# A change to a kernel

A Trainium2 kernel in raw Bass. Each change is traced through the code before it is run; then its result is given, and at the end why.

## The inputs

From the reference program:

~~~python
D_MODEL = 1024
BATCH = 1
SEQ = 1024
DEPTH = 1
DEC_BATCH = 8
DEC_SEQ = 8
PAST_LEN = 1024
PAGE_SIZE = 128
MIX_W = D_MODEL
ATTN_W = MIX_W // 2
POOL_W = MIX_W - ATTN_W
HEAD_DIM = 64
N_HEADS = ATTN_W // HEAD_DIM
N_KV_HEADS = 2
HEADS_PER_KV = N_HEADS // N_KV_HEADS
SCALE = HEAD_DIM ** -0.5
ROT_DIM = HEAD_DIM // 4
ROPE_THETA = 500000.0
CMP_LEN = 32
CMP_STRIDE = 16
CMP_HID = HEAD_DIM
SEL_BLOCK = 64
SEL_TOPN = 16
WINDOW = 512
Q_BLOCK = 128
FORCE_BONUS = 1000.0
POOL_WINDOWS = (2, 4, 8, 16)
N_POOL_GROUPS = len(POOL_WINDOWS)
POOL_CH = POOL_W // N_POOL_GROUPS
POOL_HIST = max(POOL_WINDOWS) - 1
N_MEM = 256
MEM_HEADS = 4
MEM_HEAD_DIM = 128
MEM_W = MEM_HEADS * MEM_HEAD_DIM
D_FF = 4 * D_MODEL
EPS = 1e-6
KV_W = 2 * N_KV_HEADS * HEAD_DIM
IN_SPLITS = (ATTN_W, ATTN_W + KV_W, ATTN_W + 2 * KV_W, ATTN_W + 3 * KV_W, ATTN_W + 3 * KV_W + 3 * N_HEADS)
N_IN = ATTN_W + 3 * KV_W + 3 * N_HEADS + POOL_W
kernel_name = 'nsa_pool_hybrid_decode_step'
~~~

The reference program's inputs, by name, type and shape:

~~~text
x_prompt: float32 [1, 1024, 1024]
x_sample: float32 [8, 8, 1024]
cache_cmp_kv: float32 [1, 80, 128, 2, 2, 64]
cache_sel_kv: float32 [1, 80, 128, 2, 2, 64]
cache_win_kv: float32 [1, 8, 512, 2, 2, 64]
state_pool: float32 [1, 8, 15, 512]
cache_mem_kv: float32 [1, 8, 256, 2, 4, 128]
page_table: int32 [8, 8]
mem_prompt: float32 [1, 256, 1024]
w_in: float32 [1, 1024, 1816]
pe_cmp: float32 [1, 2, 32, 64]
w_cmp1: float32 [1, 2, 2048, 64]
w_cmp2: float32 [1, 2, 64, 64]
w_pool: float32 [1, 4, 128, 128]
g_attn_out: float32 [1, 512]
pool_scale: float32 [1, 512]
w_out: float32 [1, 1024, 1024]
g_norm1: float32 [1, 1024]
g_norm2: float32 [1, 1024]
g_mem: float32 [1, 1024]
w_mq: float32 [1, 1024, 512]
w_mkv: float32 [1, 1024, 1024]
w_mo: float32 [1, 512, 1024]
g_norm3: float32 [1, 1024]
w_up: float32 [1, 1024, 4096]
w_down: float32 [1, 4096, 1024]
g_final: float32 [1024]
~~~

## The kernel

This version passes the check below. Parts that the changes do not touch are left out, as marked.

~~~python
from contextlib import ExitStack
import numpy as np
import concourse.bass as bass
from concourse import mybir
F32 = mybir.dt.float32
F32R = mybir.dt.float32r
I32 = mybir.dt.int32
ALU = mybir.AluOpType
ACT = mybir.ActivationFunctionType
AX = mybir.AxisListType
P = 128
DM = 1024
SEQ = 1024
DB, DT = 8, 8
PAST = 1024
PAGE = 128
AW = 512
NH, NG, HPG, HD = 8, 2, 4, 64
# ... lines 19 to 24 left out
STRIDE, CLEN = 16, 32
NCH = SEQ // STRIDE
NCMP = NCH - 1
SELB = 64
NMEM, MH, MD = 256, 4, 128
DFF = 4096
PW = 512
HIST = 15
EPS = 1e-6
NT = SEQ // P + 1
KC = DM // P
NEG = -1e30
TOK = SEQ + DB * DT
def rows_of(i):
    return P if i < NT - 1 else DB * DT
class Phase:
# ... lines 41 to 43 left out
    def sb(self, name, shape, dt=F32, side=None):
        return self.ctx.enter_context(self.nc.sbuf_tensor(f"{self.tag}_{name}", shape, dt, side=side))
    def ps(self, name, shape):
        return self.ctx.enter_context(self.nc.psum_tensor(f"{self.tag}_{name}", shape, F32))
    def sem(self, name):
        s = self.nc.alloc_semaphore(f"{self.tag}_{name}")
        self.sems.append(s)
        return s
# ... lines 52 to 57 left out
        self.eng, self.sem, self.n = eng, sem, 0
# ... lines 59 to 62 left out
def project(nc, tag, tiles, x_of, gain, weight, width, y, store, s_st, t, ident, rope=None, table=None, wait_stores=True):
    n_grp = -(-width // 512)
    step = -(-width // n_grp // 4) * 4
    groups = [(a, min(a + step, width)) for a in range(0, width, step)]
    RAW = 4
    with ExitStack() as ctx:
        ph = Phase(nc, ctx, tag)
# ... lines 70 to 78 left out
        acc = [[ph.ps(f"acc{b}{g}", [P, 512]) for g in range(len(groups))] for b in range(2)]
        psT = [ph.ps(f"psT{h}", [P, 4, P]) for h in range(2)]
# ... lines 81 to 90 left out
        s_hi = ph.sem("weight_hi_made")
        s_lo = ph.sem("weight_lo_made")
# ... lines 93 to 96 left out
        s_tr = ph.sem("x_transposed")
# ... lines 98 to 108 left out
        with nc.Block() as block:
# ... lines 110 to 183 left out
            def _(dve):
# ... lines 185 to 194 left out
                def rotate(chain, j, i, r):
                    q = y[0:r, i, C_Q:C_Q + AW].rearrange("p (h d) -> p h d", d=HD)
                    k = y[0:r, i, C_KS:C_KS + 2 * KVW].rearrange("p (b u g d) -> p b u g d", b=2, u=2, g=NG)[:, :, 0]
                    for part in range(2):
# ... lines 199 to 216 left out
                        last = nc.vector.tensor_tensor(o2, tt[2], tt[3], ALU.add)
# ... lines 218 to 223 left out
                def lo(j):
                    r = rows_of(tiles[j])
                    for h in range(2):
                        dve.wait_ge(s_th, 2 * j + h + 1)
                        nc.vector.tensor_tensor(xT_lo[:, j % 2, 4 * h:4 * h + 4, 0:r], psT[h][:, :, 0:r],
                                                xT_hi[:, j % 2, 4 * h:4 * h + 4, 0:r].bitcast(F32),
                                                ALU.subtract).then_inc(s_tl, 1)
# ... lines 231 to 258 left out
                def transposes(j):
                    r = rows_of(tiles[j])
                    pe.wait_ge(s_xn, j + 1)
                    for c in range(KC):
                        if j and c % 4 == 0:
                            pe.wait_ge(s_tl, 2 * (j - 1) + c // 4 + 1)
                        m = nc.tensor.transpose(psT[c // 4][:, c % 4, 0:r], x_t[0:r, j % 2, c * P:(c + 1) * P],
                                                ident[0:r, 0:r])
                        if c % 4 == 3:
                            m.then_inc(s_tr, 1)
# ... lines 269 to 292 left out
def pool_mix(nc, t, ident, yp, mT, w_raw, s_w):
# ... lines 294 to 296 left out
    with ExitStack() as ctx:
        ph = Phase(nc, ctx, "mix")
# ... lines 299 to 304 left out
        psT = [ph.ps(f"psT{k}", [P, 4, P]) for k in range(2)]
        psM = [ph.ps(f"psM{k}", [P, 512]) for k in range(2)]
        s_c = ph.sem("constants_loaded")
        s_tr = ph.sem("tile_transposed")
        s_ext = ph.sem("ext_written")
        s_d = ph.sem("difference_made")
        s_mm = ph.sem("mixed")
# ... lines 312 to 315 left out
        with nc.Block() as block:
            @block.sync
            def _(sp):
                sp.dma_start(state[:, :], t["state_pool"][0].rearrange("b s c -> (b s) c")).then_inc(s_c, 16)
                sp.dma_start(w[:, :, :], t["w_pool"][0].rearrange("g c d -> c g d")).then_inc(s_c, 16)
                sp.dma_start(edge[:, :, :], t["k_edge"]).then_inc(s_c, 16)
# ... lines 322 to 324 left out
            def _(pe):
                pe.wait_ge(s_c, 48)
                for k in range(NT + 1):
# ... lines 328 to 333 left out
                    m.then_inc(s_tr, 1)
# ... lines 335 to 343 left out
            def _(act):
                for k in range(NT + 1):
                    act.wait_ge(s_tr, k + 1)
                    if k < NT - 1:
                        dst, src = ext[:, :, HIST + k * P:HIST + (k + 1) * P], psT[k % 2][:, :, :]
                        nc.scalar.copy(dst, src).then_inc(s_ext, 1)
                        continue
                    n = DT if k == NT - 1 else HIST
                    for g in range(4):
                        dst = samples[:, g, :, HIST:seq_len] if k == NT - 1 else samples[:, g, :, 0:HIST]
# ... lines 354 to 360 left out
            def _(dve):
# ... lines 362 to 364 left out
                dve.wait_ge(s_c, 48)
                for g in range(4):
                    wide = 2 << g
                    cur, m, at = ext[:, g, :], 1, 1
                    while m < wide:
                        new = sums[:, at % 2, :]
                        chain(nc.vector.tensor_tensor(new[:, 2 * m - 1:length], cur[:, 2 * m - 1:length],
                                                      cur[:, m - 1:length - m], ALU.add))
                        cur, m, at = new, 2 * m, at + 1
                    chain(nc.vector.tensor_tensor(cur[:, HIST:2 * HIST], cur[:, HIST:2 * HIST], edge[:, g, :], ALU.mult))
                    nc.vector.scalar_tensor_tensor(diff[:, g, 0:SEQ], cur[:, HIST:p_len], 1.0 / wide,
                                                   ext[:, g, HIST:p_len], ALU.mult, ALU.subtract)
                    tail = cur[:, p_len:length].rearrange("p (b s) -> p b s", b=DB)[:, :, HIST:seq_len]
                    nc.vector.scalar_tensor_tensor(diff[:, g, SEQ:TOK].rearrange("p (b s) -> p b s", b=DB), tail,
                                                   1.0 / wide, samples[:, g, :, HIST:seq_len], ALU.mult,
                                                   ALU.subtract).then_inc(s_d, 1)
                    dve.wait_ge(s_d, g + 1)
def compress(nc, t, ident, table, o, ck_s, cv_s, ck_hi, ck_lo, cv_p, s_stored, n_stored):
    n_seq = DB + 1
# ... lines 384 to 403 stand in the diff
        s_c = ph.sem("weights_loaded")
        s_raw = [ph.sem(f"even_pages_slot{k}_loaded") for k in range(RAW)]
# ... lines 406 to 412 stand in the diff
        s_u = ph.sem("windows_multiplied")
        s_late = ph.sem("late_half_moved")
        s_z = ph.sem("hidden_made")
        s_sq = ph.sem("hidden_squared")
        s_cu = ph.sem("cubic_made")
        s_ex = ph.sem("exp_made")
        s_ge = ph.sem("gelu_made")
# ... lines 420 to 480 stand in the diff
                                     z3[:, 0, 0:DB, g, :], start=True, stop=True)
                for b in range(DB):
                    for g in range(NG):
                        nc.tensor.matmul(psV[b // 4][:, b % 4, g * HD:(g + 1) * HD], z3[:, 1, b, g, :], w2[:, 1, 0:HD],
                                         start=True, stop=True)
                for g in range(NG):
                    nc.tensor.matmul(psP[:, 0, g, :], w2[:, 0, :], z3[:, 0, DB, g, :], start=True, stop=True)
                for g in range(NG):
                    m = nc.tensor.matmul(psP[0:HD, 1, g, :], z3[:, 1, DB, g, :], w2[:, 1, 0:HD], start=True, stop=True)
                m.then_inc(s_out, 1)
            @block.scalar
            def _(act):
                for c in range(2):
                    for r in range(2):
                        src = t["w_cmp1"][0, c].rearrange("(r j p) h -> r p j h", r=2, p=P)[r]
                        act.dma_start(w1[:, c, :, r, :], src).then_inc(s_c, 16)
                    for k in range(2):
                        act.dma_start(w2[:, c, k * HD:(k + 1) * HD], t["w_cmp2"][0, c]).then_inc(s_c, 16)
# ... lines 499 to 527 stand in the diff
                nc.scalar.copy(cv_p[0:NCMP, :, 0:HD], psP[0:NCMP, 1, :, :])
                nc.scalar.copy(cv_s[:, 0:4, :], psV[0][:, :, :])
                nc.scalar.copy(cv_s[:, 4:8, :], psV[1][:, :, :]).then_inc(s_fin, 1)
            @block.vector
# ... lines 532 to 572 stand in the diff
                chain(nc.vector.tensor_tensor(cv_p[0:NCMP, :, HD:P], psP[0:NCMP, 1, :, :],
                                              cv_p[0:NCMP, :, 0:HD].bitcast(F32), ALU.subtract))
N_SEL = PAST + DT
N_WIN = WIN + DT
S_WIN0 = N_SEL
S_CMP0 = N_SEL + N_WIN
S_COLS = S_CMP0 + NCH
N_MID = PAST // SELB - 2
def sample_attention(nc, t, ident, table, o, yq, q_rot, ck_s, cv_s, aT):
    R = NH * DT
    KV = 3
    with ExitStack() as ctx:
        ph = Phase(nc, ctx, "smp")
# ... lines 586 to 604 left out
        psT = [ph.ps(f"psT{k}", [P, 512]) for k in range(2)]
        psO = ph.ps("psO", [R, P])
        psI = ph.ps("psI", [P, 512])
        s_c = ph.sem("constants_loaded")
        s_kv = [ph.sem(f"even_pages_slot{k}_loaded") for k in range(KV)]
        s_kv_odd = [ph.sem(f"odd_pages_slot{k}_loaded") for k in range(KV)]
        s_ge = ph.sem("gate_exp")
# ... lines 612 to 638 left out
        cache = t["cache_sel_kv"][0].rearrange("n p u g d -> n p (u g d)")
# ... lines 640 to 653 left out
        with nc.Block() as block:
            def load_pages(eng, first, b, queue_sem):
                if b >= KV:
                    eng.wait_ge(s_o, b - KV + 1)
                for n in range(first, PAST // PAGE, 2):
                    page = eng.value_load(table[0:1, b * DB + n:b * DB + n + 1], min_val=0,
                                          max_val=cache.shape[0] - 1)
                    eng.dma_start(sel[:, b % KV, n, :], cache[bass.DynSlice(page, 1)].rearrange("a p f -> (a p) f")
                                  ).then_inc(queue_sem[b % KV], 16)
# ... lines 663 to 689 left out
            def _(pe):
# ... lines 691 to 709 left out
                def scores(b):
# ... lines 711 to 714 left out
                    while c < S_COLS:
                        end = min(S_COLS, (c // 512 + 1) * 512, *[x for x in (S_WIN0, S_CMP0) if x > c] or [S_COLS])
# ... lines 717 to 764 left out
            def _(act):
# ... lines 766 to 812 left out
                dst = aT[:, :, SEQ:TOK].rearrange("d m (b s) -> d b m s", b=DB)
# ... lines 814 to 817 left out
            def _(dve):
# ... lines 819 to 824 left out
                for v in range(2):
                    dve.wait_ge(s_qt, v + 1)
                    src = psT[v][:, 0:HPG * R].rearrange("p (h b s) -> p b h s", h=HPG, b=DB)
                    for g in range(NG):
                        dst = q_bd[g * HD:(g + 1) * HD, v, :, g * 32:(g + 1) * 32].rearrange("p b (h s) -> p b h s", h=HPG)
# ... lines 830 to 894 left out
WB = WIN // P + 1
# ... lines 896 to 898 left out
def prompt_attention(nc, t, ident, yq, q_rot, ck_hi, ck_lo, cv_p, aT):
# ... lines 900 to 902 left out
    def key_blocks(u):
        i, _ = units[u]
        first = max(0, i - WB + 1)
# ... lines 906 to 937 left out
    with ExitStack() as ctx:
        ph = Phase(nc, ctx, "att")
# ... lines 940 to 957 left out
        psT = [ph.ps(f"psT{k}", [P, 4, P]) for k in range(3)]
# ... lines 959 to 966 left out
        s_c = ph.sem("constants_loaded")
        s_mr = ph.sem("masks_rounded")
        s_ge = ph.sem("gate_exp")
# ... lines 970 to 995 left out
        for kind, arg in steps():
# ... lines 997 to 1268 left out
def mix_out(nc, t, x_of, aT, mT, x, raw, s_w):
    with ExitStack() as ctx:
        ph = Phase(nc, ctx, "out")
# ... lines 1272 to 1280 left out
        acc = [[ph.ps(f"acc{k}{h}", [P, 512]) for h in range(2)] for k in range(2)]
        psN = [ph.ps(f"psN{k}", [P, 2]) for k in range(2)]
        s_hi = ph.sem("weight_hi_made")
        s_lo = ph.sem("weight_lo_made")
        s_c = ph.sem("constants_loaded")
        s_one = ph.sem("ones_written")
        s_x = ph.sem("x_loaded")
        s_sq = ph.sem("squares_made")
# ... lines 1289 to 1299 left out
        with nc.Block() as block:
# ... lines 1301 to 1368 left out
            def _(dve):
# ... lines 1370 to 1378 left out
                def lo(j):
                    r = rows_of(j)
                    dve.wait_ge(s_mh, j + 1)
                    nc.vector.tensor_tensor(m_lo[:, j % 2, :, 0:r], mixg[:, :, 0:r], m_hi[:, j % 2, :, 0:r].bitcast(F32),
                                            ALU.subtract).then_inc(s_ml, 1)
# ... lines 1384 to 1391 left out
                for j in range(NT):
# ... lines 1393 to 1401 left out
                    for h in range(2):
                        xh = x[0:r, j, 512 * h:512 * h + 512]
# ... lines 1404 to 1408 left out
def cross_attention(nc, t, ident, o, x):
# ... lines 1410 to 1412 left out
    R = MH * DT
    MEM = 3
    with ExitStack() as ctx:
        ph = Phase(nc, ctx, "cross")
        raw = ph.sb("raw", [P, 2, DM])
# ... lines 1418 to 1440 left out
        own = ph.sb("own", [R, AW])
        o_m = ph.sb("o_m", [R, 2, AW])
        pick = ph.sb("pick", [R, DB, DB * DT])
        psT = [ph.ps(f"psT{k}", [P, 4, P]) for k in range(2)]
# ... lines 1445 to 1449 left out
        s_hi = ph.sem("weight_hi_made")
        s_lo = ph.sem("weight_lo_made")
        s_c = ph.sem("constants_loaded")
# ... lines 1453 to 1462 left out
        s_tr = ph.sem("x_transposed")
# ... lines 1464 to 1481 left out
        s_z = ph.sem("sample_q_zeroed")
# ... lines 1483 to 1496 left out
        with nc.Block() as block:
# ... lines 1498 to 1754 left out
            def _(dve):
# ... lines 1756 to 1775 left out
                def add_y(j):
                    r = rows_of(j)
                    for half in range(2):
                        dve.wait_ge(s_y, 2 * j + half + 1)
                        xh = x[0:r, j, 512 * half:512 * half + 512]
# ... lines 1781 to 1783 left out
                for kb in range(n_kb):
                    dve.wait_ge(s_mh, kb + 1)
                    nc.vector.tensor_tensor(kT_lo[:, kb], psT[kb][:, :, :], kT_hi[:, kb].bitcast(F32),
                                            ALU.subtract).then_inc(s_mlo, 1)
                x_lo(0)
                norm(1)
                def weight_lo(c):
                    src, whi, wlo = weights[c]
                    dve.wait_ge(s_hi, c + 1)
                    nc.vector.tensor_tensor(wlo, raw[:, c % 2, 0:src.shape[-1]], whi.bitcast(F32),
                                            ALU.subtract).then_inc(s_lo, 1)
# ... lines 1795 to 1798 left out
                for j in range(n_prompt):
# ... lines 1800 to 1814 left out
                    nc.vector.tensor_tensor(oT_lo[:, :, :], psO[:, :, :], oT_hi[:, :, :].bitcast(F32),
                                            ALU.subtract).then_inc(s_ol, 1)
# ... lines 1817 to 1820 left out
                dve.wait_ge(s_z, 1)
                dve.wait_ge(s_c, 32)
# ... lines 1823 to 1853 left out
                nc.vector.tensor_tensor(oT_lo[:, :, 0:r], psO[:, :, 0:r], oT_hi[:, :, 0:r].bitcast(F32),
                                        ALU.subtract).then_inc(s_ol, 1)
                add_y(i_s)
def mlp(nc, t, ident, x, y_of, s_st):
    groups = [(0, 1, 2), (3, 4, 5), (6, 7, 8)]
    n_f = DFF // P
    PF = 2
    with ExitStack() as ctx:
        ph = Phase(nc, ctx, "mlp")
# ... lines 1863 to 1872 left out
        up_lo = ph.sb("up_lo", [P, 2, KC, P], F32R)
        dn_hi = ph.sb("dn_hi", [P, 2, DM], F32R)
        dn_lo = ph.sb("dn_lo", [P, 2, DM], F32R)
        h_r = ph.sb("h_r", [P, 3 * P])
# ... lines 1877 to 1882 stand in the diff
        s_gl = ph.sem("final_gain_loaded")
        s_r = [ph.sem("raw_loaded_even"), ph.sem("raw_loaded_odd")]
        s_uh = ph.sem("up_hi_made")
        s_ul = ph.sem("up_lo_made")
# ... lines 1887 to 1892 left out
        s_tr = ph.sem("half_tile_transposed")
        s_th = ph.sem("xT_hi_made")
        s_tl = ph.sem("xT_lo_made")
        s_up = ph.sem("hidden_multiplied")
        s_re = ph.sem("relu_made")
        s_h2 = ph.sem("relu_squared")
        s_hh = ph.sem("hidden_hi_made")
# ... lines 1900 to 1905 stand in the diff
            return sum(rows_of(i) for i in groups[g])
        def tile_steps(g):
            yield "norm", groups[g][0]
            for i in groups[g]:
                if i + 1 in groups[g]:
# ... lines 1911 to 1913 left out
        def steps():
# ... lines 1915 to 1918 left out
            for g in range(len(groups)):
                todo = [("final", i) for i in groups[g - 1]] if g else []
                todo += list(tile_steps(g + 1)) if g + 1 < len(groups) else []
                last = g == len(groups) - 1
# ... lines 1923 to 1941 left out
        for kind, arg, n in plan:
# ... lines 1943 to 1956 left out
        with nc.Block() as block:
            @block.sync
            def _(sp):
                sp.dma_start(g_3[:, :], t["g_norm3"].broadcast_to([P, DM])).then_inc(s_g, 16)
                def load(g, f, k):
                    if g or not isinstance(f, int):
                        for s in (s_uh, s_ul, s_dh, s_dl):
                            sp.wait_ge(s, f + (g * n_f + PF * (k - 1)))
                    at = bass.DynSlice(f * P + PF * P * k, PF * P)
# ... lines 1966 to 1985 left out
            def _(pe):
                def up(g, i, u, n):
                    w = width(g)
                    pe.wait_ge(s_ul, i + (u + 1))
                    for c in range(KC):
                        for n_pass, (a, b) in enumerate(((up_hi, xT_hi), (up_hi, xT_lo), (up_lo, xT_hi))):
                            m = nc.tensor.matmul(psU[n % 2][:, 0:w], a[:, u % 2, c, :], b[:, g % 2, c, 0:w],
                                                 start=(c == 0 and n_pass == 0), stop=(c == KC - 1 and n_pass == 2))
                    m.then_inc(s_up, 1)
                def down(g, i, u, first=False, end=False):
                    pe.wait_ge(s_hl, i + (u + 1))
                    pe.wait_ge(s_dl, i + (u + 1))
                    at = 0
                    for k, tile in enumerate(groups[g]):
                        r = rows_of(tile)
# ... lines 2001 to 2006 stand in the diff
                                                        start=(first and n_pass == 0), stop=(end and n_pass == 2))
                        at += r
                    last.then_inc(s_dn, 1)
                n_t = 0
                for kind, arg, n in plan:
                    if kind in ("x", "f") and n >= 2:
                        pe.wait_ge(*drained[n - 2])
                    if kind == "x":
# ... lines 2015 to 2020 left out
                        m.then_inc(s_tr, 1)
# ... lines 2022 to 2039 left out
            def _(act):
# ... lines 2041 to 2055 left out
                def down_part(i, u):
                    k, a = u % 4 // PF, u % PF
                    if reached(i, u, 2):
                        act.wait_ge(s_dn, i + (u - 1))
                    nc.scalar.copy(dn_hi[:, u % 2], dn_raw[:, k, a, :]).then_inc(s_dh, 1)
                def hidden(g, i, u, n):
# ... lines 2062 to 2071 left out
                    nc.scalar.activation(h_r[:, 0:w], psU[n % 2][:, 0:w], ACT.Relu).then_inc(s_re, 1)
                    act.wait_ge(s_re, i + (u + 1))
                    if reached(i, u, 2):
                        act.wait_ge(s_dn, i + (u - 1))
                    nc.scalar.activation(h_hi[:, u % 2, 0:w], h_r[:, 0:w], ACT.Square).then_inc(s_hh, 1)
                    if not is_last(i, u):
                        down_part(i, u + 1)
                for kind, arg, n in plan:
# ... lines 2080 to 2082 left out
                    elif kind == "x":
                        g, i, h = arg
                        act.wait_ge(s_tr, n_t + 1)
                        k = i - groups[g][0]
                        r = rows_of(i)
                        if g >= 2:
                            act.wait_ge(s_up, n_f * (g - 1))
                        src = psU[n % 2][:, :].rearrange("p (c t) -> p c t", c=4)[:, :, 0:r]
                        nc.scalar.copy(xT_hi[:, g % 2, 4 * h:4 * h + 4, k * P:k * P + r], src).then_inc(s_th, 1)
                        n_t += 1
                    elif kind == "f":
                        hidden(*arg, n)
                    elif kind == "loop":
                        g, m0, m1 = arg
# ... lines 2097 to 2102 stand in the diff
                        n_s += 1
            @block.vector
            def _(dve):
                chain = Chain(dve, s_dve)
                n_s = n_t = 0
                def rms(which, i):
# ... lines 2109 to 2111 left out
                    nc.vector.tensor_scalar(st[:, 1:2], st[:, 0:1], 1.0 / DM, EPS, ALU.mult, ALU.add).then_inc(s_ms, 1)
# ... lines 2113 to 2115 left out
                def up_part(i, u):
                    k, a = u % 4 // PF, u % PF
                    dve.wait_ge(s_uh, i + (u + 1))
                    nc.vector.tensor_tensor(up_lo[:, u % 2], up_raw[:, k, :, a * P:(a + 1) * P],
                                            up_hi[:, u % 2].bitcast(F32), ALU.subtract).then_inc(s_ul, 1)
                def down_part(i, u):
                    k, a = u % 4 // PF, u % PF
                    dve.wait_ge(s_dh, i + (u + 1))
                    nc.vector.tensor_tensor(dn_lo[:, u % 2], dn_raw[:, k, a, :], dn_hi[:, u % 2].bitcast(F32),
                                            ALU.subtract).then_inc(s_dl, 1)
                def hidden(g, i, u):
# ... lines 2127 to 2130 left out
                    if not is_last(i, u):
                        up_part(i, u + 1)
                    dve.wait_ge(s_re, i + (u + 1))
                    if reached(i, u, 1):
                        dve.wait_ge(s_hl, i + u)
# ... lines 2136 to 2141 stand in the diff
                        down_part(i, u + 1)
                dve.wait_ge(s_g, 16)
                for kind, arg, n in plan:
                    if kind == "norm":
                        i = arg
# ... lines 2147 to 2149 left out
                        if i >= 2:
                            dve.wait_ge(s_tr, 2 * (i - 1))
                        nc.vector.scalar_tensor_tensor(xs[0:r, i % 2, :], x[0:r, i, :], f, g_3[0:r, :], ALU.mult,
                                                       ALU.mult).then_inc(s_xn, 1)
                    elif kind == "x":
# ... lines 2155 to 2160 left out
                        nc.vector.tensor_tensor(xT_lo[sl], src, xT_hi[sl].bitcast(F32), ALU.subtract).then_inc(s_tl, 1)
                        n_t += 1
                    elif kind == "f":
                        hidden(*arg)
                    elif kind == "loop":
# ... lines 2166 to 2169 left out
                    elif kind == "end":
                        g = arg[0]
                        for k, i in enumerate(groups[g]):
                            r = rows_of(i)
                            for half in range(2):
# ... lines 2175 to 2180 stand in the diff
                        r = rows_of(i)
                        dve.wait_ge(s_gl, 16)
                        f = rms(1, i)
                        n_s += 1
                        nc.vector.scalar_tensor_tensor(x[0:r, i, :], x[0:r, i, :], f, g_last[0:r, :], ALU.mult,
                                                       ALU.mult).then_inc(s_y, 1)
IN_NAMES = ["x_prompt", "x_sample", "cache_cmp_kv", "cache_sel_kv", "cache_win_kv", "state_pool", "cache_mem_kv",
            "page_table", "mem_prompt", "w_in", "pe_cmp", "w_cmp1", "w_cmp2", "w_pool", "g_attn_out", "pool_scale",
            "w_out", "g_norm1", "g_norm2", "g_mem", "w_mq", "w_mkv", "w_mo", "g_norm3", "w_up", "w_down", "g_final"]
OUTS = [("y_prompt", (1, SEQ, DM)), ("y_sample", (DB, DT, DM)),
        ("p_cmp_kv", (1, 1, SEQ, 2, NG, HD)), ("p_sel_kv", (1, 1, SEQ, 2, NG, HD)),
# ... lines 2192 to 2194 left out
def constants():
# ... lines 2196 to 2199 left out
    first = np.zeros((P, 4, HIST), np.float32)
# ... lines 2201 to 2215 left out
    own = (np.arange(AW)[None] // MD == np.arange(MH * DT)[:, None] // DT).astype(np.float32)
# ... lines 2217 to 2223 left out
def build(nc, t, o):
    with ExitStack() as ctx:
# ... lines 2226 to 2229 left out
        ident = top.sb("ident", [P, P])
# ... lines 2231 to 2234 left out
        with ExitStack() as c2:
# ... lines 2236 to 2238 left out
            out = o["p_mem_kv"].rearrange("l a (i p) u h d -> (l a i) p (u h d)", p=P)
            def store_mem(eng, sem, i):
                eng.dma_start(out[i], y[:, i, :]).then_inc(sem, 16)
                return 1
            project(nc, "mem", [0, 1], lambda i: mem[i], t["g_mem"][0], t["w_mkv"][0], 2 * AW, y, store_mem, stored[0], t, ident,
# ... lines 2244 to 2250 stand in the diff
        q_rot = ys.sb("q_rot", [P, NT, NH, ROT])
        with ExitStack() as c2:
            def store_kv(eng, sem, i):
                n = 0
                if i == 0:
                    old = t["cache_win_kv"][0].rearrange("b n u g d -> b n (u g d)")
                    new = o["s_win_kv"][0].rearrange("b n u g d -> b n (u g d)")
                    eng.dma_start(new[:, 0:WIN - DT, :], old[:, DT:WIN, :]).then_inc(sem, 16)
                    n += 1
                for name, c in (("cmp", C_KC), ("sel", C_KS), ("win", C_KW)):
                    if i < NT - 1:
                        dst = o[f"p_{name}_kv"][0, 0].rearrange("n u g d -> n (u g d)")
                        at = i * P - (SEQ - dst.shape[0])
                        if at < 0:
                            continue
                        eng.dma_start(dst[at:at + P, :], yq[:, i, c:c + KVW]).then_inc(sem, 16)
                        n += 1
                    elif name != "win":
                        dst = o[f"s_{name}_kv"][0].rearrange("b n u g d -> (b n) (u g d)")
                        eng.dma_start(dst, yq[0:DB * DT, i, c:c + KVW]).then_inc(sem, 16)
                        n += 1
                    else:
                        dst = o["s_win_kv"][0].rearrange("b n u g d -> b n (u g d)")
                        for b in range(DB):
                            eng.dma_start(dst[b, WIN - DT:WIN, :], yq[b * DT:b * DT + DT, i, c:c + KVW]).then_inc(sem, 16)
# ... lines 2276 to 2278 left out
            n_kv_stores = project(nc, "qkv", all_tiles, x_of, t["g_norm1"][0], t["w_in"][0][:, 0:C_PI], C_PI, yq, store_kv,
                    stored[2], t, ident, rope=(q_rot, cs),
                                  wait_stores=False)
        with ExitStack() as c3:
            ph = Phase(nc, c3, "ckv")
            ck_hi = ph.sb("ck_hi", [P, NG, NCH], F32R)
            ck_lo = ph.sb("ck_lo", [P, NG, NCH], F32R)
            cv_p = ph.sb("cv_p", [HD, NG, P], F32R)
            with ExitStack() as c4:
                ph = Phase(nc, c4, "ckv_s")
# ... lines 2289 to 2294 stand in the diff
        mT = mixed.sb("mT", [P, 4, TOK], side="right")
        w_out_raw = mixed.sb("w_out_raw", [P, KC, DM], side="right")
        s_w_out = [mixed.sem(f"w_out_slice{c}_loaded") for c in range(KC)]
        with ExitStack() as c2:
            ph = Phase(nc, c2, "poolin")
            yp = ph.sb("yp", [P, NT, PW])
            sp_out = o["s_pool"][0]
            def store_pool(eng, sem, i):
                if i == NT - 2:
                    eng.dma_start(o["p_pool"][0, 0], yp[P - HIST:P, i, :]).then_inc(sem, 16)
                    return 1
                if i == 0:
                    eng.dma_start(sp_out[:, 0:HIST - DT, :], t["state_pool"][0, :, DT:HIST, :]).then_inc(sem, 16)
                    return 1
                if i == NT - 1:
                    for b in range(DB):
                        eng.dma_start(sp_out[b, HIST - DT:HIST, :], yp[b * DT:b * DT + DT, i, :]).then_inc(sem, 16)
# ... lines 2312 to 2335 left out
~~~

## The check

Each version is built for the chip and then run in the instruction-level simulator with its race detector on. The run must end, and the outputs must be finite and agree with the reference within bounds. A version can fail by a data race, a semaphore race, a deadlock, NaN or inf, wrong values, a read of memory that it has not written, or a refusal by the build. The simulator fills memory that was never written with NaN and refuses most reads of bytes that still belong to an earlier tile.

## Change 1, to the kernel above

~~~diff
--- before.py
+++ after.py
@@ -384,20 +384,24 @@
     pairs = PAGE // 2
     n_j = STRIDE // 2
     RAW = 3
+    LATE = 2
     with ExitStack() as ctx:
         ph = Phase(nc, ctx, "cmp")
         raw = ph.sb("raw", [P, RAW, 4, 2, 2 * NG, HD])
-        paired = ph.sb("paired", [P, 2, 4, 2 * NG, 2, HD])
-        rT = ph.sb("rT", [P, 2, 2 * NG, 4 * P])
+        paired = ph.sb("paired", [P, 4, 2 * NG, 2, HD])
+        rT_hi = ph.sb("rT_hi", [P, 2, 2 * NG, 2, 4 * P], F32R)
+        rT_lo = ph.sb("rT_lo", [P, 2, 2 * NG, 2, 4 * P], F32R)
         w1 = ph.sb("w1", [P, 2, n_j, 2, HD])
+        w1_hi = ph.sb("w1_hi", [P, 2, n_j, 2 * HD], F32R)
+        w1_lo = ph.sb("w1_lo", [P, 2, n_j, 2 * HD], F32R)
         w2 = ph.sb("w2", [HD, 2, 2 * HD])
         pe_t = ph.sb("pe_t", [P, 2, 2 * n_j])
         pe_b = ph.sb("pe_b", [HD, 2])
         late = ph.sb("late", [HD, 2, NG, NCMP])
-        z = ph.sb("z", [HD, 2, n_seq, NG, NCH])
+        z = ph.sb("z", [HD, 2, 4, NG, NCH])
         z3 = ph.sb("z3", [HD, 2, n_seq, NG, NCH])
         psT = [ph.ps(f"psT{k}", [P, 4, P]) for k in range(2)]
-        psU = [ph.ps(f"psU{k}", [P, 2, NG, NCH]) for k in range(2)]
+        psU = [ph.ps(f"psU{k}", [P, 2, NG, 2, NCH]) for k in range(2)]
         psE = ph.ps("psE", [HD, 2])
         psV = [ph.ps(f"psV{k}", [HD, 4, 2 * HD]) for k in range(2)]
         psP = ph.ps("psP", [P, 2, 2, HD])
@@ -406,7 +410,10 @@
         s_raw_odd = [ph.sem(f"odd_pages_slot{k}_loaded") for k in range(RAW)]
         s_pair = ph.sem("columns_paired")
         s_tr = ph.sem("tile_transposed")
-        s_rT = ph.sem("tile_copied")
+        s_rh = ph.sem("tile_hi_made")
+        s_rl = ph.sem("tile_lo_made")
+        s_wh = ph.sem("weight_hi_made")
+        s_wl = ph.sem("weight_lo_made")
         s_pe = ph.sem("pe_term_made")
         s_peb = ph.sem("pe_term_copied")
         s_pl = ph.sem("pe_loaded")
@@ -420,61 +427,77 @@
         s_out = ph.sem("outputs_multiplied")
         s_fin = ph.sem("hi_parts_copied")
         s_dve = ph.sem("vector_chain")
-        cache = t["cache_cmp_kv"][0].rearrange("n (p r) u g d -> n p (r u g d)", r=2)
-        own = o["p_cmp_kv"][0, 0].rearrange("(k p r) u g d -> p k (r u g d)", p=P, r=2)
+        cache = t["cache_cmp_kv"][0].rearrange("n (m j r) u g d -> n j m (r u g d)", j=n_j, r=2)
+        own = o["p_cmp_kv"][0, 0].rearrange("(k h m j r) u g d -> k h j m (r u g d)", h=2, j=n_j, r=2, m=pairs // n_j)
+        batches = [range(a, min(a + 2, n_seq)) for a in range(0, n_seq, 2)]
         with nc.Block() as block:
-            def load_pages(eng, first, queue_sem):
-                for q in range(DB):
+            def load_pages(eng, first, queue_sem, qs):
+                for q in qs:
                     if q >= RAW:
                         eng.wait_ge(s_pair, 4 * (q - RAW + 1))
                     for n in range(first, PAST // PAGE, 2):
                         page = eng.value_load(table[0:1, q * DB + n:q * DB + n + 1], min_val=0,
                                               max_val=cache.shape[0] - 1)
                         dst = raw[pairs * (n % 2):pairs * (n % 2) + pairs, q % RAW, n // 2].rearrange("p r c d -> p (r c d)")
-                        eng.dma_start(dst, cache[bass.DynSlice(page, 1)].rearrange("a p f -> (a p) f")
+                        eng.dma_start(dst, cache[bass.DynSlice(page, 1)].rearrange("a j m f -> (a j) m f")
                                       ).then_inc(queue_sem[q % RAW], 16)
             @block.sync
             def _(sp):
-                load_pages(sp, 0, s_raw)
+                load_pages(sp, 0, s_raw, range(DB))
                 sp.wait_ge(s_pair, 4 * (DB - RAW + 1))
                 sp.wait_ge(s_stored, 16 * n_stored)
-                sp.dma_start(raw[:, DB % RAW].rearrange("p k r c d -> p k (r c d)"), own).then_inc(s_raw[DB % RAW], 16)
+                for n in range(PAST // PAGE):
+                    dst = raw[pairs * (n % 2):pairs * (n % 2) + pairs, DB % RAW, n // 2].rearrange("p r c d -> p (r c d)")
+                    sp.dma_start(dst, own[n // 2, n % 2]).then_inc(s_raw[DB % RAW], 16)
             @block.gpsimd
             def _(pool):
-                load_pages(pool, 1, s_raw_odd)
+                load_pages(pool, 1, s_raw_odd, range(RAW))
+                n = DB // 2
+                for q in range(n_seq):
+                    pool.wait_ge(s_raw[q % RAW], 16 * (n * (q // RAW + 1) if q < DB else n * (q // RAW) + 2 * n))
+                    if q < DB:
+                        pool.wait_ge(s_raw_odd[q % RAW], 16 * n * (q // RAW + 1))
+                    for k in range(4):
+                        if q:
+                            pool.wait_ge(s_tr, 4 * (q - 1) + k + 1)
+                        nc.gpsimd.tensor_copy(paired[:, k], raw[:, q % RAW, k].rearrange("p r c d -> p c r d")).then_inc(s_pair, 1)
+                    if q + RAW < DB:
+                        load_pages(pool, 1, s_raw_odd, [q + RAW])
             @block.tensor
             def _(pe):
                 def transposes(q):
                     for k in range(4):
-                        pe.wait_ge(s_pair, 4 * q + k + 1)
                         u = 4 * q + k
+                        pe.wait_ge(s_pair, u + 1)
                         if u >= 2:
-                            pe.wait_ge(s_rT, u - 1)
+                            pe.wait_ge(s_rl, u - 1)
                         for cg in range(2 * NG):
-                            m = nc.tensor.transpose(psT[u % 2][:, cg, :], paired[:, q % 2, k, cg].rearrange("p r d -> p (r d)"),
-                                                    ident[:, :])
+                            m = nc.tensor.transpose(psT[u % 2][:, cg, :], paired[:, k, cg].rearrange("p r d -> p (r d)"), ident[:, :])
                         m.then_inc(s_tr, 1)
                 transposes(0)
                 pe.wait_ge(s_c, 16 * 8)
-                for q in range(n_seq):
-                    if q + 1 < n_seq:
-                        transposes(q + 1)
-                    if q == 1:
+                for v, qs in enumerate(batches):
+                    for q in qs:
+                        if q + 1 < n_seq:
+                            transposes(q + 1)
+                    pe.wait_ge(s_rl, 4 * (qs[-1] + 1))
+                    pe.wait_ge(s_wl, 2)
+                    if v >= 2:
+                        pe.wait_ge(s_z, batches[v - 2][-1] + 1)
+                    for c in range(2):
+                        for j in range(n_j):
+                            for n_pass, (a, b) in enumerate(((w1_hi, rT_hi), (w1_hi, rT_lo), (w1_lo, rT_hi))):
+                                mov = b[:, v % 2, NG * c:NG * c + NG, 0:len(qs), :].rearrange("p g q (x j m) -> p j g (q x) m", j=n_j, m=8)
+                                m = nc.tensor.matmul(psU[v % 2][:, c, :, 0:len(qs), :], a[:, c, j, :], mov[:, j],
+                                                     start=(j == 0 and n_pass == 0), stop=(j == n_j - 1 and n_pass == 2))
+                    m.then_inc(s_u, 1)
+                    if v == 0:
                         pe.wait_ge(s_pl, 32)
                         for c in range(2):
                             for k in range(2 * n_j):
                                 m = nc.tensor.matmul(psE[:, c:c + 1], w1[:, c, k % n_j, k // n_j, :], pe_t[:, c, k:k + 1],
                                                      start=(k == 0), stop=(k == 2 * n_j - 1))
                         m.then_inc(s_pe, 1)
-                    pe.wait_ge(s_rT, 4 * (q + 1))
-                    if q >= 2:
-                        pe.wait_ge(s_z, q - 1)
-                    for c in range(2):
-                        for j in range(n_j):
-                            mov = rT[:, q % 2, NG * c:NG * c + NG, :].rearrange("p g (n j) -> p j g n", j=n_j)[:, j]
-                            m = nc.tensor.matmul(psU[q % 2][:, c, :, :], w1[:, c, j, :, :].rearrange("p r h -> p (r h)"),
-                                                 mov, start=(j == 0), stop=(j == n_j - 1))
-                    m.then_inc(s_u, 1)
                 pe.wait_ge(s_ge, n_seq)
                 for g in range(NG):
                     nc.tensor.matmul(psT[0][g * HD:(g + 1) * HD, :, :].rearrange("p a b -> p (a b)"), w2[:, 0, 0:HD],
@@ -499,29 +522,34 @@
                 for c in range(2):
                     act.dma_start(pe_t[:, c, :], t["pe_cmp"][0, c].rearrange("l d -> (l d)").rearrange("(j p) -> p j", p=P),
                                   allow_slow_non_contiguous=True).then_inc(s_pl, 16)
+                act.wait_ge(s_c, 16 * 8)
+                for c in range(2):
+                    nc.scalar.copy(w1_hi[:, c, :, :], w1[:, c, :, :, :].rearrange("p j r h -> p j (r h)")).then_inc(s_wh, 1)
                 def late_half(act, q):
-                    act.wait_ge(s_u, q + 1)
+                    act.wait_ge(s_u, q // 2 + 1)
                     if q:
                         act.wait_ge(s_z, q)
                     for c in range(2):
-                        m = nc.scalar.copy(late[:, c, :, :], psU[q % 2][HD:P, c, :, 1:NCH])
+                        m = nc.scalar.copy(late[:, c, :, :], psU[q // 2 % 2][HD:P, c, :, q % 2, 1:NCH])
                     m.then_inc(s_late, 1)
-                for q in range(n_seq + 3):
+                for q in range(n_seq + LATE + 2):
                     if q < n_seq:
                         for k in range(4):
                             u = 4 * q + k
                             act.wait_ge(s_tr, u + 1)
-                            if q >= 2:
-                                act.wait_ge(s_u, q - 1)
-                            nc.scalar.copy(rT[:, q % 2, :, k * P:(k + 1) * P], psT[u % 2][:, :, :]).then_inc(s_rT, 1)
-                    if 0 <= q - 1 < n_seq:
-                        late_half(act, q - 1)
-                    if 0 <= q - 2 < n_seq:
-                        act.wait_ge(s_z, q - 1)
-                        nc.scalar.activation(z3[:, :, q - 2], z[:, :, q - 2], ACT.Square).then_inc(s_sq, 1)
-                    if 0 <= q - 3 < n_seq:
-                        act.wait_ge(s_cu, q - 2)
-                        nc.scalar.activation(z3[:, :, q - 3], z3[:, :, q - 3], ACT.Exp,
+                            if q >= 4:
+                                act.wait_ge(s_u, q // 2 - 1)
+                            nc.scalar.copy(rT_hi[:, q // 2 % 2, :, q % 2, k * P:(k + 1) * P], psT[u % 2][:, :, :]).then_inc(s_rh, 1)
+                    if 0 <= q - LATE < n_seq:
+                        late_half(act, q - LATE)
+                    if 0 <= q - LATE - 1 < n_seq:
+                        p = q - LATE - 1
+                        act.wait_ge(s_z, p + 1)
+                        nc.scalar.activation(z3[:, :, p], z[:, :, p % 4], ACT.Square).then_inc(s_sq, 1)
+                    if 0 <= q - LATE - 2 < n_seq:
+                        p = q - LATE - 2
+                        act.wait_ge(s_cu, p + 1)
+                        nc.scalar.activation(z3[:, :, p], z3[:, :, p], ACT.Exp,
                                              scale=-2.0 * 0.7978845608028654).then_inc(s_ex, 1)
                 act.wait_ge(s_out, 1)
                 nc.scalar.copy(ck_hi[:, :, :], psP[:, 0, :, :])
@@ -532,41 +560,46 @@
             def _(dve):
                 chain = Chain(dve, s_dve)
                 nc.vector.memset(z[:, :, :, :, NCMP:NCH], 0.0)
-                def pair(q):
-                    n = DB // 2
-                    dve.wait_ge(s_raw[q % RAW], 16 * (n * (q // RAW + 1) if q < DB else n * (q // RAW) + 1))
-                    if q < DB:
-                        dve.wait_ge(s_raw_odd[q % RAW], 16 * n * (q // RAW + 1))
-                    if q >= 2:
-                        dve.wait_ge(s_tr, 4 * (q - 1))
+                def lo(q):
                     for k in range(4):
-                        nc.vector.tensor_copy(paired[:, q % 2, k], raw[:, q % RAW, k].rearrange("p r c d -> p c r d")
-                                              ).then_inc(s_pair, 1)
-                pair(0)
-                for q in range(n_seq + 3):
-                    if q + 1 < n_seq:
-                        pair(q + 1)
-                    if q == 1:
+                        u = 4 * q + k
+                        dve.wait_ge(s_rh, u + 1)
+                        if q >= 4:
+                            dve.wait_ge(s_u, q // 2 - 1)
+                        at = (slice(None), q // 2 % 2, slice(None), q % 2, slice(k * P, (k + 1) * P))
+                        nc.vector.tensor_tensor(rT_lo[at], psT[u % 2][:, :, :], rT_hi[at].bitcast(F32), ALU.subtract
+                                                ).then_inc(s_rl, 1)
+                for c in range(2):
+                    dve.wait_ge(s_wh, c + 1)
+                    nc.vector.tensor_tensor(w1_lo[:, c, :, :], w1[:, c, :, :, :].rearrange("p j r h -> p j (r h)"),
+                                            w1_hi[:, c, :, :].bitcast(F32), ALU.subtract).then_inc(s_wl, 1)
+                for q in range(n_seq + LATE + 2):
+                    if q < n_seq:
+                        lo(q)
+                    if q == LATE:
                         dve.wait_ge(s_pe, 1)
                         nc.vector.tensor_copy(pe_b[:, :], psE[:, :]).then_inc(s_peb, 1)
                         dve.wait_ge(s_peb, 1)
-                    if 0 <= q - 1 < n_seq:
-                        dve.wait_ge(s_late, q)
+                    if 0 <= q - LATE < n_seq:
+                        p = q - LATE
+                        dve.wait_ge(s_late, p + 1)
                         for c in range(2):
-                            m = nc.vector.scalar_tensor_tensor(z[:, c, q - 1, :, 0:NCMP], psU[(q - 1) % 2][0:HD, c, :, 0:NCMP],
+                            m = nc.vector.scalar_tensor_tensor(z[:, c, p % 4, :, 0:NCMP], psU[p // 2 % 2][0:HD, c, :, p % 2, 0:NCMP],
                                                                pe_b[:, c:c + 1], late[:, c, :, :], ALU.add, ALU.add)
                         m.then_inc(s_z, 1)
-                    if 0 <= q - 2 < n_seq:
-                        w = z3[:, :, q - 2]
-                        dve.wait_ge(s_sq, q - 1)
+                    if 0 <= q - LATE - 1 < n_seq:
+                        p = q - LATE - 1
+                        w = z3[:, :, p]
+                        dve.wait_ge(s_sq, p + 1)
                         chain(nc.vector.tensor_scalar(w, w, 0.044715, 1.0, ALU.mult, ALU.add))
-                        nc.vector.tensor_tensor(w, w, z[:, :, q - 2], ALU.mult).then_inc(s_cu, 1)
-                    if 0 <= q - 3 < n_seq:
-                        w = z3[:, :, q - 3]
-                        dve.wait_ge(s_ex, q - 2)
+                        nc.vector.tensor_tensor(w, w, z[:, :, p % 4], ALU.mult).then_inc(s_cu, 1)
+                    if 0 <= q - LATE - 2 < n_seq:
+                        p = q - LATE - 2
+                        w = z3[:, :, p]
+                        dve.wait_ge(s_ex, p + 1)
                         chain(nc.vector.tensor_scalar(w, w, 1.0, None, ALU.add))
                         chain(nc.vector.reciprocal(w, w))
-                        nc.vector.tensor_tensor(w, w, z[:, :, q - 3], ALU.mult).then_inc(s_ge, 1)
+                        nc.vector.tensor_tensor(w, w, z[:, :, p % 4], ALU.mult).then_inc(s_ge, 1)
                 dve.wait_ge(s_fin, 1)
                 nc.vector.tensor_copy(ck_s[:, :, :], psT[0][:, :, :].rearrange("p a b -> p (a b)").rearrange("p (b n) -> p b n", b=DB))
                 nc.vector.tensor_tensor(ck_lo[:, :, :], psP[:, 0, :, :], ck_hi[:, :, :].bitcast(F32), ALU.subtract)
@@ -1877,6 +1910,7 @@
         h_2 = ph.sb("h_2", [P, 3 * P])
         h_hi = ph.sb("h_hi", [P, 2, 3 * P], F32R)
         h_lo = ph.sb("h_lo", [P, 2, 3 * P], F32R)
+        low_rows = ph.sb("low_rows", [DB * DT, 2, 512])
         acc = [[ph.ps(f"acc{k}{h}", [P, 512]) for h in range(2)] for k in range(3)]
         psU = [ph.ps(f"psU{k}", [P, 512]) for k in range(2)]
         s_g = ph.sem("gain_loaded")
@@ -1900,6 +1934,7 @@
         s_hl = ph.sem("hidden_lo_made")
         s_dn = ph.sem("hidden_block_used")
         s_acc = ph.sem("half_added")
+        s_lr = ph.sem("low_rows_moved")
         s_y = ph.sem("y_ready")
         s_dve = ph.sem("vector_chain")
         def width(g):
@@ -2001,6 +2036,12 @@
                         for half in range(2):
                             if first and g:
                                 pe.wait_ge(s_acc, 6 * (g - 1) + 2 * k + half + 1)
+                            if tile == NT - 1:
+                                for n_pass, b in enumerate((dn_hi, dn_lo)):
+                                    last = nc.tensor.matmul(acc[k][half][:, :], h_hi[:, u % 2, at:at + 2 * r],
+                                                            b[:, u % 2, 512 * half:512 * half + 512],
+                                                            start=(first and n_pass == 0), stop=(end and n_pass == 1))
+                                continue
                             for n_pass, (a, b) in enumerate(((h_hi, dn_hi), (h_hi, dn_lo), (h_lo, dn_hi))):
                                 last = nc.tensor.matmul(acc[k][half][0:r, :], a[:, u % 2, at:at + r],
                                                         b[:, u % 2, 512 * half:512 * half + 512],
@@ -2097,6 +2138,11 @@
                         with act.Fori(m0, m1, 4) as i:
                             for u in range(4):
                                 hidden(g, i, u, n + u)
+                    elif kind == "end" and NT - 1 in groups[arg[0]]:
+                        act.wait_ge(s_dn, n_f * (arg[0] + 1))
+                        r = DB * DT
+                        for half in range(2):
+                            nc.scalar.copy(low_rows[:, half, :], acc[NT - 1 - groups[arg[0]][0]][half][r:2 * r, :]).then_inc(s_lr, 1)
                     elif kind == "final":
                         act.wait_ge(s_acc, 2 * (arg + 1))
                         norm(1, arg)
@@ -2136,6 +2182,10 @@
                     nc.vector.tensor_tensor(h_2[:, 0:w], h_r[:, 0:w], h_r[:, 0:w], ALU.mult).then_inc(s_h2, 1)
                     dve.wait_ge(s_h2, i + (u + 1))
                     dve.wait_ge(s_hh, i + (u + 1))
+                    if NT - 1 in groups[g]:
+                        w -= DB * DT
+                        nc.vector.tensor_tensor(h_hi[:, u % 2, w + DB * DT:w + 2 * DB * DT], h_2[:, w:w + DB * DT],
+                                                h_hi[:, u % 2, w:w + DB * DT].bitcast(F32), ALU.subtract)
                     nc.vector.tensor_tensor(h_lo[:, u % 2, 0:w], h_2[:, 0:w], h_hi[:, u % 2, 0:w].bitcast(F32),
                                             ALU.subtract).then_inc(s_hl, 1)
                     if not is_last(i, u):
@@ -2175,6 +2225,9 @@
                                 if k == 0 and half == 0:
                                     dve.wait_ge(s_dn, n_f * (g + 1))
                                 xh = x[0:r, i, 512 * half:512 * half + 512]
+                                if i == NT - 1:
+                                    dve.wait_ge(s_lr, half + 1)
+                                    chain(nc.vector.tensor_tensor(xh, low_rows[:, half, :], xh, ALU.add))
                                 nc.vector.tensor_tensor(xh, acc[k][half][0:r, :], xh, ALU.add).then_inc(s_acc, 1)
                     else:
                         i = arg
@@ -2244,7 +2297,6 @@
                     table=table)
         mix_scope = top.ctx.enter_context(ExitStack())
         mixed = Phase(nc, mix_scope, "mixed")
-        aT = mixed.sb("aT", [P, 4, TOK], side="right")
         yq_scope = top.ctx.enter_context(ExitStack())
         ys = Phase(nc, yq_scope, "proj")
         yq = ys.sb("yq", [P, NT, C_PI])
@@ -2289,6 +2341,7 @@
                 ck_s = ph.sb("ck_s", [P, DB, NCH])
                 cv_s = ph.sb("cv_s", [HD, DB, P])
                 compress(nc, t, ident, table, o, ck_s, cv_s, ck_hi, ck_lo, cv_p, stored[2], n_kv_stores)
+                aT = mixed.sb("aT", [P, 4, TOK], side="right")
                 sample_attention(nc, t, ident, table, o, yq, q_rot, ck_s, cv_s, aT)
             prompt_attention(nc, t, ident, yq, q_rot, ck_hi, ck_lo, cv_p, aT)
         yq_scope.close()
~~~

### Trace

1. Hunks in order.
- `compress` buffers: `paired` loses its double buffer, `rT` becomes `rT_hi`/`rT_lo` (F32R, two batch slots of two sequences), `w1_hi`/`w1_lo` are new, `z` becomes a ring of 4, `psU` is [P,2,NG,2,NCH].
- Semaphores: `s_rT` is replaced by `s_rh`, `s_rl`, `s_wh`, `s_wl`.
- Body: cache and `own` views permuted to (j m); pairing moves from Vector to GpSimd; PE works in batches of two with three passes; Scalar and Vector pipelines run one step later (`LATE = 2`).
- `mlp`: `low_rows`, `s_lr`; tile 8 uses a 128-column stationary; Scalar copies rows 64:128; Vector writes the low part into `h_hi` and adds `low_rows`.
- `build`: `aT` is allocated after `compress`.

2. Index order. Page pairs land on partition 64*(n%2)+8j+m, slot n//2, holding row pair (m j). After the transpose the column is 128k+64h+8j+m. `"p g q (x j m) -> p j g (q x) m"` has x=8 of stride 64, and q of stride 512 = 8*64, so (q x) merges. Chunk = 8x+m, x=2k+h, which is the sequence order. For `own`, 1024 = 4*2*8*8*2 gives the same map. The values agree.

3. Operand shapes. The moving operand is [P,2,16,8] = 256 columns and the output [P,2,2,64] = 256. The unchanged `w2` matmul already writes [64,512] from a [64,8,64] operand, so unequal free shapes are accepted there. `psU` is 2*2*2*64 fp32 = 2048 B, one bank; banks total 2+2+1+2+1 = 8. The c=0 group stops before c=1 starts; the Trainium skill's PSUM page says a start clears bits and not data, so c=0 survives.
The page DMA has destination [64,512] and source [8,8,512], 32768 elements each. Whether the builder splits the destination is not shown by any printed line. This stays open as a risk, not a finding.

4. Raw loads. Slot 2 on `s_raw`: q=2 reaches 64, q=5 reaches 128, q=8 adds eight DMAs to 256. The wait for q=8 is 16*(4*2+8) = 256. For q=5 it is 16*4*2 = 128 on each queue's semaphore. Refills wait `s_pair` 4*(q-RAW+1): q=3 waits 4, q=8 waits 24. GpSimd issues its refill of q+3 only after its own copies of q and waits for their completion. No two refills of one slot are in flight, so no partial count can satisfy a wait.

5. `paired` with one buffer: may GpSimd overwrite before the transpose reads? q=1, k=0 waits `s_tr` >= 1, the transpose of u=0; q=8, k=3 waits 32. PE reads after `s_pair` u+1. Closed. GpSimd touches only SBUF, and each output partition comes from the same partition.

6. PE, Scalar and Vector by hand.
- `transposes(0)`, (1), (2): u=8 waits `s_rl` 7 and u=11 waits 10. Scalar `hi(2)` and Vector `lo(2)` sit before `late_half(0)` and the `s_pe` wait, so both can supply them. Batch 0 waits `s_rl` 8 and `s_wl` 2, then `s_u`=1, `s_pe`=1.
- q=4: `hi(4)` and `lo(4)` wait `s_u` 1, available. PE's `transposes(4)` needs `s_rl` up to 18, inside `lo(4)`. Scalar then waits `s_u` 2 for `late_half(2)`; batch 1 needs `s_rl` 16. It advances.
- q=6 waits `s_u` 2 for the slot batch 1 read. Batch 2 waits `s_z` 2.
- q=8 waits `s_u` 3, since batch 2 last used slot 0. Batch 4 waits `s_rl` 36 and `s_z` 6.
- Last trip q=12: `s_cu` 9 and `s_ex` 9, giving `s_ge` 9. No cycle.

7. Bank conflicts. `lo` reads `psT[u%2]` after `s_rh` u+1, so Scalar's read has ended; PE refills that bank after `s_rl` u-1. In `psU`, two sequences now share a bank: can `late_half(1)` run beside the z step of 0? Scalar waits `s_z` >= q = 1 first, and Vector's z step waits `s_late` p+1. They alternate. PE writes the other bank until `s_z` covers the whole older batch. Closed.

8. New operand sources. `w1_hi` follows Scalar's `s_c` 128, which covers the eight weight DMAs; `w1_lo` follows `s_wh`; PE waits `s_wl` 2. `rT_lo` follows `s_rh`, and PE's `s_rl` covers both halves through Vector's wait. Nothing is read before it is written.

9. `z` ring. z(4) is written in loop 6 over z(0). Square(0) was waited through `s_sq` 1; the Vector multiply `gelu(0)` ran in loop 4, and the chained waits of `gelu(1)` in loop 5 come after it in a strict FIFO queue. The column NCMP is memset in all four slots and never overwritten. Closed.

10. Space. `compress` holds 24576+8192+65536+24576+1024+128+8+1008+4096+9216 = 138360 B. With `yq` 46944, `q_rot` 4608, `ident` 512 and the compressed outputs 8192 it is 198616 B. The Trainium skill's SBUF page puts usable space near 208 KiB, 212992 B. `aT` is 17408 B and would not fit, which its move resolves. Remaining small tiles are left out, so an exact total cannot be formed.

11. `aT` move. It enters `mixed.ctx`, which outlives `c4`, and still precedes `mT` and `w_out_raw` on the right side. Its first printed writer is `sample_attention`, after allocation. Order is kept.

12. `mlp` hidden for group 2: width 320. After `w -= 64`, w=256; Vector writes `h_hi[320:384]` from columns 256:320, inside 384. It follows `s_hh`; Scalar had waited `s_dn` i+(u-1) before reusing the slot, so PE's old read is over. The next Vector op on the FIFO queue raises `s_hl`, which PE waits before reading. `h_lo[256:320]` is now stale, but tile 8 never reads `h_lo`.

13. `down` for tile 8: at=256, stationary 256:384 is 128 columns [hi, lo]; output rows 0:64 are hi and 64:128 are lo. Start falls on pass 0 and stop on pass 1. `continue` skips only the rest of the half loop, so `at += r` and `last.then_inc` still run. The extra lo*lo term is part of the exact product.

14. Group end. Scalar waits `s_dn` 96, then copies acc[2][0] and acc[2][1] rows 64:128, raising `s_lr` 1 and 2. Vector waits half+1 before reading the same bank; meanwhile it reads acc[0], acc[1], or acc[2][0] while Scalar is in acc[2][1]. The add into `xh` is chained before the second add. `s_acc` still rises twice per tile. Left-out plan lines do not alter these waits.

15. Weighing. No printed line yields a race, cycle, wrong index or unwritten read. The riskiest new access is the shared `psU` bank, closed by `act.wait_ge(s_z, q)`. The remaining doubts are the page DMA's unequal shapes and the unprinted SBUF tiles. The forecast is a pass.

Verdict before the run: it passes the check (chance of passing: 71 in 100).

### Result

The version passed the check.

## Why change 1 passed

A near version deadlocked:

~~~text
DeadlockException: Deadlock detected!
simulate(): machine quiescent with 18 timeline(s) still parked — deadlock:
  Core 0: PE waits for DVE, DVE waits for PE.
  The program has branches, so an instruction said to be still to come may never run.
  Core 0: PE is stuck at I-2809 (Matmult, kernel.py:475): cmp_tile_lo_made (Sem114) is 12 and must be >= 13. DVE I-3419 
~~~

From that version to this one:

~~~diff
--- before.py
+++ after.py
@@ -481,11 +481,4 @@
                         if q + 1 < n_seq:
                             transposes(q + 1)
-                    if v == 1:
-                        pe.wait_ge(s_pl, 32)
-                        for c in range(2):
-                            for k in range(2 * n_j):
-                                m = nc.tensor.matmul(psE[:, c:c + 1], w1[:, c, k % n_j, k // n_j, :], pe_t[:, c, k:k + 1],
-                                                     start=(k == 0), stop=(k == 2 * n_j - 1))
-                        m.then_inc(s_pe, 1)
                     pe.wait_ge(s_rl, 4 * (qs[-1] + 1))
                     pe.wait_ge(s_wl, 2)
@@ -499,4 +492,11 @@
                                                      start=(j == 0 and n_pass == 0), stop=(j == n_j - 1 and n_pass == 2))
                     m.then_inc(s_u, 1)
+                    if v == 0:
+                        pe.wait_ge(s_pl, 32)
+                        for c in range(2):
+                            for k in range(2 * n_j):
+                                m = nc.tensor.matmul(psE[:, c:c + 1], w1[:, c, k % n_j, k // n_j, :], pe_t[:, c, k:k + 1],
+                                                     start=(k == 0), stop=(k == 2 * n_j - 1))
+                        m.then_inc(s_pe, 1)
                 pe.wait_ge(s_ge, n_seq)
                 for g in range(NG):
~~~

The easiest break is the order between the `psE` product on PE and Vector's wait for it. In loop `q == LATE`, which is 2, Vector runs `lo(2)`, bringing `s_rl` to 12, then stops at `dve.wait_ge(s_pe, 1)`. PE must therefore raise `s_pe` without needing a thirteenth `s_rl`.

The passing code does this under `if v == 0:`, after batch 0. By then PE has issued transposes up to u=11, whose wait `pe.wait_ge(s_rl, u - 1)` asks for 10, and batch 0 asks for 8. Both lie within what `lo(0)` to `lo(2)` supply.

The near version had the block under `if v == 1:`, after that batch's transposes. With `qs` 2 and 3, PE first runs `transposes(3)` and `transposes(4)`. At u=14 it needs `s_rl` 13, the first count of `lo(3)`, which Vector issues only in loop 3, after the `s_pe` wait. The message shows this state: PE at I-2809, `cmp_tile_lo_made` "is 12 and must be >= 13", and "PE waits for DVE, DVE waits for PE". I-3419's text is cut off; it is likely the `s_pe` wait.

The rule comes from the code: each engine's waits run in program order, and these two formed a cycle.

The trace in hindsight. Step 6 decided it. It places Vector's `lo(2)` before "the `s_pe` wait", finds that u=11 waits 10, and raises `s_pe` after batch 0. It does not spell out that `lo(3)` lies behind that wait, the point the near version fails on. Step 15 named the shared `psU` bank as the riskiest access instead.



The result settles two doubts for this build and simulator: the page DMA's unequal shapes in step 3 were accepted, and the SBUF total that step 10 could not complete fitted. Step 14 set the left-out plan lines aside without tracing them; the run found no fault there. No chip run is shown.

To carry over. When a software pipeline is deepened or batched, count for each one-off product the semaphore values its engine must reach before issuing it, and check that the consumer can supply them before its own wait for that product.
